# A change to a kernel

A Trainium2 kernel in raw Bass. Each change is traced through the code before it is run; then its result is given, and at the end why.

## The inputs

From the reference program:

~~~python
D_MODEL = 1024
BATCH = 1
SEQ = 512
DEPTH = 2
N_MIXERS = 2
HEAD_DIM_A = 64
DIL_GROUPS = ((128, 1), (512, 4), (2048, 16))
HEADS_PER_GROUP_A = 6
N_HEADS_A = HEADS_PER_GROUP_A * len(DIL_GROUPS)
WIDTH_A = N_HEADS_A * HEAD_DIM_A
N_BUCKETS = 32
T5_MAX_DISTANCE = 1024
N_HEADS_B = 16
QK_NOPE_DIM = 64
QK_ROPE_DIM = 32
V_HEAD_DIM = 64
Q_LORA_RANK = 256
KV_LORA_RANK = 128
WIDTH_B = N_HEADS_B * V_HEAD_DIM
IN_B = Q_LORA_RANK + KV_LORA_RANK + QK_ROPE_DIM + WIDTH_B
ROPE_THETA = 10000.0
Q_BLOCK = 128
DEPTH_A = (DEPTH + N_MIXERS - 1) // N_MIXERS
DEPTH_B = DEPTH // N_MIXERS
DEEPNORM_ALPHA = (2.0 * DEPTH) ** 0.25
DEEPNORM_BETA = (8.0 * DEPTH) ** -0.25
LN_EPS = 1e-5
RMS_EPS = 1e-6
NEG_INF = -1e30
N_META = 16
D_RNN = D_MODEL
LRU_HEADS = 16
LRU_HEAD_DIM = D_RNN // LRU_HEADS
CONV_A = 4
LRU_C = 8.0
D_CONV = D_MODEL
CONV_B = 3
N_GROUPS = 4
EXPERTS_PER_GROUP = 8
N_EXPERTS = N_GROUPS * EXPERTS_PER_GROUP
TOP_K = 2
D_EXPERT = D_MODEL // 2
BLK = 128
def setup_inputs(seed=0):
    out = dict(first_inputs(seed))
    for name, value in second_inputs(seed + 1).items():
        if name != "x":
            out[name + "_2"] = value
    return out
def setup_inputs(seed=0):
    import zlib
    import numpy as np
    out = dict(_drawn_inputs(seed))
    spreads = {}
    factors = {'c': 2.848,
     'rel_bias': 8.0,
     'ada_b': 8.0,
     'a_w_in': 4.845,
     'a_w_out': 6.33,
     'b_w_in': 2.958,
     'b_q_norm': 8.0,
     'b_w_uq': 8.0,
     'b_kv_norm': 8.0,
     'b_w_out': 2.967,
     'lru_conv_b_2': 3.353,
     'lru_b_a_2': 41.419,
     'lru_b_i_2': 21.352,
     'moe_b_group_2': 5.532,
     'moe_b_expert_2': 17.858}
    for name, (base, spread) in spreads.items():
        noise = np.random.default_rng([zlib.crc32(name.encode()), seed]).standard_normal(out[name].shape)
        drawn = base * np.exp(spread * noise) if base else spread * noise
        out[name] = __import__('jax').numpy.asarray(drawn.astype(out[name].dtype))
    for name, factor in factors.items():
        out[name] = (out[name] * factor).astype(out[name].dtype)
    return out
~~~

## The kernel

This version passes the check below. Parts that the changes do not touch are left out, as marked.

~~~python
# ... lines 1 to 3 stand in the diff
from concourse import mybir
F32 = mybir.dt.float32
BF16 = mybir.dt.bfloat16
I32 = mybir.dt.int32
U32 = mybir.dt.uint32
ALU = mybir.AluOpType
ACT = mybir.ActivationFunctionType
AX = mybir.AxisListType
P = 128
D = 1024
DC = D // P
S = 512
NT = S // P
META = 16
TM = META + S
GROUPS = 3
HPG = 6
HD = 64
WA = GROUPS * HPG * HD
GW = HPG * HD
# ... lines 24 to 33 left out
NE = 32
# ... lines 35 to 39 left out
HEAVY = 7
FIXED = 2
NBS = NE + HEAVY
NPR = (NBS + 1) // 2
NOVER = 16
NBLK = NBS + NOVER
EMPTY = 1 << 12
ALPHA = 4.0 ** 0.25
# ... lines 48 to 55 stand in the diff
    large = exact + (np.log(np.maximum(n, 1).astype(np.float32) / np.float32(exact)) / np.float32(np.log(1024 / exact))
                     * (half - exact)).astype(np.int32)
    return np.where(rel > 0, half, 0) + np.where(n < exact, n, np.minimum(large, half - 1))
def constants():
    d = 255 - np.arange(2 * 256)
    sel = np.zeros((NB + 1, GROUPS, 512), np.float32)
    for g, dil in enumerate(DILS):
# ... lines 63 to 69 left out
    heads = np.zeros((HPG, GC, P), np.float32)
# ... lines 71 to 74 left out
    ang = np.arange(S, dtype=np.float32)[:, None] * inv[None, :]
# ... lines 76 to 81 left out
def expert_stream(l):
    out = [("expert", l, (e, w)) for e in range(FIXED) for w in range(2)] + [("expert", l, (e, 2)) for e in range(FIXED)]
    for e in range(FIXED, NE):
        out += [("expert", l, (e, w)) for w in range(2)] + [("expert", l, (e - 1, 2))] * (e > FIXED)
    return out + [("expert", l, (NE - 1, 2))]
def plan_slabs():
    out = [("ada", 0, s) for s in FIRST_MODS]
    for g in range(GROUPS):
# ... lines 90 to 94 left out
    out += [("win_a", 0, (3, g)) for g in range(GROUPS)]
# ... lines 96 to 100 left out
    out += [("sc_in", 0, (t, h)) for h in range(2) for t in (1, 2, 0)] + [("sc_out", 0, s) for s in range(2)]
    out += expert_stream(1)
    return out
STREAM = plan_slabs()
# ... lines 105 to 115 stand in the diff
        prev.append(last.get(s))
        use.append(1 if prev[-1] is None else use[prev[-1]] + 1)
# ... lines 118 to 124 stand in the diff
               ("b_i", 8), ("lam", 8)):
    PROWS[_n] = _at
    _at += _k
NROWS = _at
# ... lines 129 to 134 left out
    return [NE - FIXED + s if s < FIXED else HEAVY_AT.index(s) if s in HEAVY_AT else next(light) for s in range(NE)]
RANK = expert_ranks()
def expert_blocks():
    return [(s, RANK[s] + min(RANK[s], HEAVY) + i) for s in range(NE) for i in range(1 + (RANK[s] < HEAVY))]
# ... lines 139 to 144 stand in the diff
    after = [[order[i - 1]] if i else [] for i in range(len(order))]
    if hold:
        after[1:4] = [], [order[0]], [order[1], order[2]]
    return after
# ... lines 149 to 180 left out
for _i, (_l, _s) in enumerate(LATE_MODS):
# ... lines 182 to 185 left out
for _g in range(2):
    FILL_A[33 + _g] += [f"negmax{_g}", f"den{_g}"]
JOBS = plan_jobs()
JOB = {n: i for i, n in enumerate(JOBS)}
assert len(JOB) == len(JOBS)
OUT = {n: i for i, n in enumerate(n for n in JOBS if n[:3] == "out")}
UNITS_A = [(0, 2 * c + i, n) for c in range(GC) for n in range(NT) for i in range(2)] + \
    [(g, h, None) for g in (1, 2) for h in range(HPG)]
# ... lines 194 to 199 left out
def build(nc, a, out):
    with ExitStack() as ctx:
        def sb(name, shape, dt=F32):
            return ctx.enter_context(nc.sbuf_tensor(name, shape, dt))
# ... lines 204 to 212 stand in the diff
        ones_h = sb("ones_h", [P, P], BF16)
        cols = sb("cols", [P, LN0 + LNROWS])
        csilu = sb("csilu", [P, 2, DC])
        fold1 = csilu
        mod = sb("mod", [P, 2, 24])
# ... lines 218 to 245 stand in the diff
        bias12 = [at(R0 + 11520 + 768 * g, HPG * P).rearrange("p (h j) -> p h j", j=P) for g in range(2)]
        scores_sb = [at(R0 + 13056 + 512 * i, 512) for i in range(3)]
        pt_a = [at(4608, 512), at(R0 + 14592, 512), lnp[:, 1, 0:512], lnp[:, 1, 512:D]]
        x_first = at(qkv_at[1], NT * D).rearrange("p (t d) -> p t d", d=D)
        q_g = [at(qkv_at[g % 2], GC * S).rearrange("p (c t) -> p c t", t=S) for g in range(GROUPS)]
        k_g = [at(qkv_at[g % 2] + 1536, GC * S).rearrange("p (c t) -> p c t", t=S) for g in range(GROUPS)]
        v_g = [at(qkv_at[g % 2] + 3072, NT * GW).rearrange("p (t f) -> p t f", f=GW) for g in range(GROUPS)]
        sg_a = at(qkv_at[1], 9 * S).rearrange("p (c t) -> p c t", t=S)
        rows_m = at(R0 + 9216, 3 * S).rearrange("p (g t) -> p g t", t=S)
        rows_d = at(R0 + 10752, 3 * S).rearrange("p (g t) -> p g t", t=S)
        rows_t = at(R0 + 12288, S)
        rows_s = at(R0 + 12800, S)
        vB = at(0, NT * D).rearrange("p (t f) -> p t f", f=D)
        sgB = at(R0, DC * S).rearrange("p (c t) -> p c t", t=S)
        qB = [at(R0 + 4096 + 512 * i, S) for i in range(4)]
        kB = [at(R0 + 8192 + 512 * i, S) for i in range(4)]
        q_swap = at(R0 + 10240, S)
        krB = at(R0 + 6144, S)
        latB = at(R0 + 6656, 3 * S).rearrange("p (c t) -> p c t", t=S)
        rot = at(R0 + 11264, 2 * S).rearrange("p (c t) -> p c t", t=S)
        tmp_b = [at(R0 + 12288, S), at(R0 + 12800, S)]
        pt_b = [at(4096, 512), at(R0 + 14592, 512), at(4608, 512), at(R0 + 10752, 512)]
        oT_b = HT[:, :, META:TM]
        yT = at(R0, DC * TM).rearrange("p (c t) -> p c t", t=TM)
        sT = at(R0 + 4224, 2 * TM).rearrange("p (c t) -> p c t", t=TM)
        gx = at(R0 + 5280, 2 * TM).rearrange("p (c t) -> p c t", t=TM)
        root = at(R0 + 6336, 2 * TM).rearrange("p (c t) -> p c t", t=TM)
        wa_bd = at(R0 + 7392, 4 * P).rearrange("p (t i f) -> p t i f", t=2, i=2)
        upad = at(R0 + 12672, TM + 3)
        tA = at(R0 + 13204, TM)
        tB = at(R0 + 13732, TM)
        xcs = [at(R0 + 8192 + TM * i, TM) for i in range(2)]
        NC_ = S + 2
# ... lines 279 to 295 stand in the diff
        tq = at(RT + 640, 5 * NE).rearrange("p (t n) -> p t n", n=NE)
        ohb = at(RT + 800, 80).bitcast(BF16).rearrange("p (t n) -> p t n", n=NE)
        g8 = at(RT + 880, 40).rearrange("p (t n) -> p t n", n=8)
        e8 = at(RT + 920, 40).rearrange("p (t n) -> p t n", n=8)
        gi8 = at(RT + 960, 40).bitcast(U32).rearrange("p (t n) -> p t n", n=8)
# ... lines 301 to 320 stand in the diff
        part_no = at(R0 + 15170, 1)
        ovf = at(RT + 1250, NOVER + 1)
        prow = at(R0, P)
        prow2 = at(R0 + 128, P)
        brow = at(R0 + 256, 1536).rearrange("p (g i) -> p g i", g=3)
        bsel = at(R0 + 1792, 1536).rearrange("p (g i) -> p g i", g=3)
# ... lines 327 to 333 stand in the diff
        bvec = dram("bias_vectors", [HPG, 3, 512])
        x1_d = dram("x1_rows", [S, D])
        h_d = [dram(f"h_rows{l}", [(TM, S)[l], D]) for l in range(2)]
        ya_d = [dram(f"assignment_rows{l}", [2 * (TM, S)[l], D]) for l in range(2)]
        ya_half = [y.rearrange("r (h d) -> (r h) d", h=2) for y in ya_d]
        slab_landed = [sem(f"slab_landed{i}") for i in range(SLABS)]
        proj_done = sem("proj_done")
        proj_free = [sem(f"proj_free{i}") for i in range(2)]
# ... lines 342 to 347 stand in the diff
        csilu_ready, mod_row, mod_sum = sem("csilu_ready"), sem("mod_row"), sem("mod_sum")
        diag_ready = sem("diag_ready")
        turned = sem("turned")
        turn_copied = [sem(f"turn_copied{h}") for h in range(2)]
# ... lines 352 to 355 left out
        factors_ready, yT_ready, silu_ready = sem("factors_ready"), sem("yT_ready"), sem("silu_ready")
# ... lines 357 to 363 left out
        route_ready = sem("route_ready")
        fac_in, fac_exp = sem("fac_in"), sem("fac_exp")
        s_ready, root_ready = sem("s_ready"), sem("root_ready")
        lam_a, lam_b = sem("lam_a"), sem("lam_b")
# ... lines 368 to 374 stand in the diff
        zg_ready, gate_done = sem("zg_ready"), sem("gate_done")
        yo_sent = [sem(f"yo_sent{i}") for i in range(2)]
        yin_in = [sem(f"yin_in{t}") for t in range(5)]
        alpha_done, scale_ready = sem("alpha_done"), sem("scale_ready")
        comb_done, squares_ready = sem("comb_done"), sem("squares_ready")
        ov = [{n: sem(f"over_{n}{l}") for n in ("w", "x", "xt", "xc", "g", "t", "z", "hs", "tg", "h", "y", "yo", "out")}
              for l in range(2)]
# ... lines 382 to 388 stand in the diff
            return slice(0, META) if tile == 4 else slice(META + P * tile, META + P * (tile + 1))
        def rows_of(tile):
            return META if tile == 4 else P
        LN_TILES = [(l, t) for l, ts in ((0, range(4)), (1, range(4)), (2, (4, 0, 1, 2, 3)), (3, (4, 0, 1, 2, 3)),
                                         (4, range(4)), (5, range(4))) for t in ts]
        LN = {k: i for i, k in enumerate(LN_TILES)}
# ... lines 395 to 398 left out
        COMBINED = {k: i for i, k in enumerate(k for k in LN_TILES if k[0] in (3, 5))}
        TURNED = {k: i for i, k in enumerate((k, t) for k in range(6) for t in (((4,) if 2 <= k <= 4 else ()) + (0, 1, 2, 3)))}
# ... lines 401 to 415 left out
        def pair_rows(j):
            return P if 2 * j + 1 < NBS else CAP
# ... lines 418 to 423 left out
        def backwards(ap):
            dims = [list(x) for x in ap.ap]
            step, n = dims[-1]
            return bass.AP(ap.tensor, ap.offset + step * (n - 1), dims[:-1] + [[-step, n]])
        def spread(ap, at_dim, n):
            dims = [list(x) for x in ap.ap]
# ... lines 430 to 443 left out
        def consumed(turn):
            kind, l, s = STREAM[turn]
            if kind == "expert":
                at_, w = s
                return (gate_done, gu_ready, y_ready)[w], NBS * l + BLOCKS_TO[at_]
            last = {
                "ada": lambda: f"mod{l}_{s}",
                "win_a": lambda: f"qkv{s[1]}_{(2, 5, 9)[s[0]]}" if s[0] < 3 else f"sgA_{3 * s[1] + 2}",
                "wout_a": lambda: "outA_3",
                "win_b": lambda: ("lat_3", "sgB_3", "sgB_7")[s],
                "ukv": lambda: "kn_15", "uq": lambda: "kn_15",
                "wout_b": lambda: "outB_3",
                "lru_in": lambda: f"{'ux' if s > 1 else 'uy'}_{3 + 4 * (s % 2)}",
                "lru_out": lambda: "outC_3",
                "sc_in": lambda: f"{('bg', 'cg', 'cv')[s[0]]}_{3 + 4 * s[1]}",
                "sc_out": lambda: "outD_3",
            }[kind]()
            return proj_done, JOB[last] + 1
        def source(kind, l, s):
# ... lines 463 to 472 left out
            if kind == "win_b":
                lo = (0, 416, 928)[s]
                return cols_(a["b_w_in"][0], lo, (416, 512, 512)[s])
            if kind == "ukv":
                return rows_(a["b_w_ukv"][0], 0, KVL)
            if kind == "uq":
                return rows_(a["b_w_uq"][0], 0, QL)
            if kind == "wout_b":
                return rows_(a["b_w_out"][0], 512 * s, 512)
            if kind == "lru_in":
                return cols_(a["lru_w_in_2"][0], 512 * s, 512)
            if kind == "lru_out":
                return rows_(a["lru_w_out_2"][0], 512 * s, 512)
            if kind == "sc_in":
                return cols_(a["sc_w_in_2"][0], D * s[0] + 512 * s[1], 512)
# ... lines 488 to 496 left out
        def expert_slab(turn, w):
            return shaped(turn, DC, FE) if w < 2 else shaped(turn, 2, 2 * D)
        def landed(eng, turn):
            eng.wait_ge(slab_landed[SLOT[turn]], 16 * USE[turn])
        @block.sync
        def _(sp):
            def dense(turn):
                if PREV[turn] is not None:
                    sp.wait_ge(*consumed(PREV[turn]))
                src = source(*STREAM[turn])
                sp.dma_start(shaped(turn, src.shape[1], src.shape[2]), src).then_inc(slab_landed[SLOT[turn]], 16)
            def experts(l):
                chosen, first = {}, TURN[("expert", l, (0, 0))]
                for _, _, (at_, w) in expert_stream(l):
                    turn = TURN[("expert", l, (at_, w))]
                    if (at_, w) == (FIXED, 0):
                        sp.wait_ge(order_ready, l + 1)
                    if at_ < FIXED:
                        chosen[at_] = at_
                    elif w == 0:
                        chosen[at_] = sp.value_load(order_i[RANK[at_]:RANK[at_] + 1, 0:1], min_val=0, max_val=NE - 1)
# ... lines 518 to 526 stand in the diff
                        dense(turn)
                o, base = ov[l], first + RING - 1
                sp.wait_ge(y_ready, NBS * (l + 1))
                sp.wait_ge(route_ready, l + 1)
                n_over = sp.value_load(over_i[0:1, NOVER:NOVER + 1], min_val=0, max_val=NOVER)
                with sp.If(n_over > 0):
                    for j in range(NOVER):
                        with sp.If(n_over > j):
                            if j:
                                sp.wait_ge(o["y"], j)
                            e = sp.value_load(over_i[0:1, j:j + 1], min_val=0, max_val=NE - 1)
                            for w in range(3):
                                sp.dma_start(expert_slab(base + w, w), expert_source(l, e, w)).then_inc(o["w"], 16)
                            sp.wait_ge(o["y"], j + 1)
                        with sp.Else():
                            sp.nop()
                with sp.Else():
                    sp.nop()
            load_params(sp, PARAMS[:5])
            e0, e1 = TURN[("expert", 0, (0, 0))], TURN[("expert", 1, (0, 0))]
            for turn in range(2):
                dense(turn)
            sp.dma_start(x_first, a["x"][0].rearrange("(t p) d -> p t d", p=P)).then_inc(x_in, 16)
# ... lines 550 to 552 left out
            for t in range(5):
                sp.wait_ge(yin_in[t], 16)
# ... lines 555 to 558 left out
        def _(pe):
            count = [0]
            def begin(name, ahead=0):
                n = count[0] + ahead
                assert JOBS[n] == name, (JOBS[n], name)
# ... lines 564 to 569 left out
            def product(dst, pairs):
                for i, (w, m) in enumerate(pairs):
# ... lines 572 to 929 left out
            pe.wait_ge(yT_ready, DC - 1)
# ... lines 931 to 933 left out
            pe.wait_ge(yT_ready, DC)
            out_and_turn(3, (4, 0, 1, 2, 3), lambda t, middle: token_major(f"outC_{t}", t, lambda k: yT[:, k, tokens(t)], parts_c, middle),
                         router(0), hold=True)
            def route(l):
# ... lines 938 to 945 left out
                end(product(b0[:, 0:NE], [(ones_h[0:NE, :], above[0:NE, :])]))
# ... lines 947 to 949 left out
                pe.matmul(b0[:, 0:NBLK], ones[0:1, :], empty_row, start=True, stop=False)
                for i in range(n):
                    r = rows_of(i // 2)
                    pe.wait_ge(hot_ready, (0, 10)[l] + i + 1)
                    ins = pe.matmul(b0[:, 0:NBLK], row_hot[0:r, i, :], block_hot[0:r, i, :], start=False, stop=i == n - 1)
                end(ins)
            def turn_rows(rows, n):
                for c in range(DC):
                    o = P * (c % 4)
                    ins = pe.transpose(ps[:, c // 4, o:o + n], rows[0:n, c:D:DC], ident[0:n, 0:n])
                return ins
# ... lines 961 to 970 left out
            def down(w, hidden, bank_):
                for k in range(FC):
                    for i in range(2):
                        o = D * (k % 2) + 512 * i
                        ins = pe.matmul(ps[CAP * i:CAP * (i + 1), bank_, :], hidden[:, k // 2, k % 2, :], w[:, k // 2, o:o + 512],
                                        start=k == 0, stop=k == FC - 1)
# ... lines 977 to 986 stand in the diff
                J = NPR * l + n // 2
                rows_t = xeT[J % 2][:, :, CAP * (n % 2):CAP * (n % 2 + 1)]
                pe.wait_ge(xet_copied, J + 1)
# ... lines 990 to 997 left out
            def block_turn(l, n):
                B = NBS * l + n
# ... lines 1000 to 1002 left out
                turn_hidden(hs[B % 2], 4 + B % 2).then_inc(tg_ready, 1)
            def block_out(l, n):
                B = NBS * l + n
                td = TURN[("expert", l, (BLOCKS[n][0], 2))]
# ... lines 1007 to 1010 left out
                down(expert_slab(td, 2), hb[B % 2], 6 + B % 2).then_inc(y_ready, 1)
            def over_blocks(l):
                o, base = ov[l], TURN[("expert", l, (0, 0))] + RING - 1
                pe.wait_ge(route_ready, l + 1)
                n_over = pe.value_load(over_i[0:1, NOVER:NOVER + 1], min_val=0, max_val=NOVER)
                with pe.If(n_over > 0):
                    for j in range(NOVER):
                        with pe.If(n_over > j):
                            pe.wait_ge(o["x"], 16 * (j + 1))
                            turn_rows(xe[0], CAP).then_inc(o["xt"], 1)
                            pe.wait_ge(o["xc"], DC * (j + 1))
                            pe.wait_ge(o["w"], 48 * (j + 1))
                            wide(expert_slab(base, 0), 0, xeT[0][:, :, 0:CAP], 2)
                            wide(expert_slab(base + 1, 1), 1, xeT[0][:, :, 0:CAP], 2).then_inc(o["g"], 1)
                            pe.wait_ge(o["hs"], j + 1)
                            turn_hidden(hs[0], 4).then_inc(o["tg"], 1)
                            pe.wait_ge(o["h"], j + 1)
                            down(expert_slab(base + 2, 2), hb[0], 6).then_inc(o["y"], 1)
                            pe.wait_ge(o["yo"], j + 1)
# ... lines 1030 to 1033 left out
            def experts(l):
# ... lines 1035 to 1047 left out
                pe.wait_ge(yo_ready, NBS * (l + 1))
# ... lines 1049 to 1051 left out
            HALVES = ((META - 2, META - 2 + 257), (META - 2 + 257, TM))
            first = [(f"{n}_0", t, shaped(t, DC, 512), slice(0, P), HALVES)
# ... lines 1054 to 1103 left out
        def _(act):
# ... lines 1105 to 1153 left out
            def sums(t):
                n = LN[(5, t)]
                x, o = X[:, t, :], 32 * (n % 2)
                act.wait_ge(comb_done, COMBINED[(5, t)] + 1)
# ... lines 1158 to 1164 left out
                act.activation(squared, x, ACT.Square, bias=spec[:, o + 1:o + 2], accum_out=spec[:, o + 2:o + 3]).then_inc(squares_ready, 1)
# ... lines 1166 to 1221 left out
            for u in range(NUA + 1):
                if u < NUA:
                    g, h, n = UNITS_A[u]
                    act.wait_ge(max_ready, u + 1)
                    sp = scores_sb[u % 3]
                    if g == 0:
                        w = P * (min(NT, n + 2) - max(0, n - 1))
                        act.activation(sp[:, 0:w], sp[:, 0:w], ACT.Exp, bias=negm[:, 0, n, h:h + 1],
                                       accum_out=den[:, 0, n, h:h + 1]).then_inc(probs_ready, 1)
# ... lines 1231 to 1248 left out
            act.activation(at(R0 + 9216, 3 * S)[0:HPG, :], at(R0 + 9216, 3 * S)[0:HPG, :], ACT.Exp).then_inc(fac_exp, 1)
# ... lines 1250 to 1290 left out
            def lru_decay(c):
                if c >= 2:
                    act.wait_ge(yT_ready, c - 1)
# ... lines 1294 to 1318 left out
            def xet_copy(l, j):
                J, n = NPR * l + j, pair_rows(j)
                act.wait_ge(xt_done, J + 1)
                if J >= 2:
                    act.wait_ge(gu_ready, NBS * l + max(0, 2 * j - 2))
# ... lines 1324 to 1330 left out
            def gate_tanh(B):
# ... lines 1332 to 1334 left out
                act.activation(zg[B % 2], ps[:, 2 + B % 2, 0:256], ACT.Tanh, scale=0.5).then_inc(tanh_ready, 1)
            def yo_copy(B):
# ... lines 1337 to 1339 left out
                act.activation(yo[B % 2], ps[:, 6 + B % 2, :], ACT.Copy).then_inc(yo_ready, 1)
            def experts(l):
# ... lines 1342 to 1355 left out
                with act.If(n_over > 0):
                    for j in range(NOVER):
                        with act.If(n_over > j):
                            act.wait_ge(o["xt"], j + 1)
                            for c in range(DC):
                                act.activation(xeT[0][:, c, 0:CAP], turned_pair(CAP)[:, c, :], ACT.Identity,
                                               scale=row_cols[:, l, 0, c:c + 1], bias=row_cols[:, l, 1, c:c + 1]).then_inc(o["xc"], 1)
                            act.wait_ge(o["g"], j + 1)
                            act.activation(zg[0], ps[:, 2, 0:256], ACT.Tanh, scale=0.5).then_inc(o["t"], 1)
# ... lines 1365 to 1369 left out
                            act.activation(yo[0], ps[:, 6, :], ACT.Copy).then_inc(o["yo"], 1)
# ... lines 1371 to 1395 left out
        def _(vec):
# ... lines 1397 to 1558 left out
            def scores_max_a(u):
# ... lines 1560 to 1565 left out
                b, sp = ps[:, 4 + u % 2, :], scores_sb[u % 3]
                if g == 0:
# ... lines 1568 to 1573 left out
                    vec.tensor_reduce(negm[:, 0, n, h:h + 1], sp[:, 0:w], AX.X, ALU.max, negate=True).then_inc(max_ready, 1)
                else:
# ... lines 1576 to 1578 left out
                    vec.tensor_reduce(negm[:, g, :, h], tiles4(sp), AX.X, ALU.max, negate=True).then_inc(max_ready, 1)
# ... lines 1580 to 1779 left out
            def lru_scan(c):
# ... lines 1781 to 1787 left out
                vec.scalar_tensor_tensor(yT[:, c, :], sT[:, c % 2, :], 0.25, yT[:, c, :], ALU.mult, ALU.mult).then_inc(yT_ready, 1)
# ... lines 1789 to 1810 left out
            def route(l):
# ... lines 1812 to 1830 left out
                vec.tensor_scalar(above[0:NE], key[0:NE], cnt[0:NE, 1, 0:1], None, ALU.is_lt).then_inc(above_ready, 1)
# ... lines 1832 to 1862 left out
                step(vec.tensor_copy(place, place_i))
                for i in range(2 * nt):
                    mark(vec.tensor_scalar(row_hot[:, i, :], column_no, place[:, i:i + 1], None, ALU.is_equal))
                    vec.tensor_scalar(block_hot[:, i, :], block_no, place[:, 10 + i:11 + i], assign_no[:, i:i + 1],
                                      ALU.is_equal, ALU.mult).then_inc(hot_ready, 1)
                vec.wait_ge(pg_exp, l + 1)
                step(vec.tensor_reduce(sm[:, 6, 0:nt], adr[:, 0:nt, 0:NG], AX.X, ALU.add))
                step(vec.scalar_tensor_tensor(sm[:, 7, 0:nt], sm[:, 5, 0:nt], 1.0, sm[:, 6, 0:nt], ALU.add, ALU.mult))
                step(vec.reciprocal(gates[:, 0, 0:nt], sm[:, 7, 0:nt]))
                mark(vec.tensor_tensor(gates[:, 1, 0:nt], gates[:, 0, 0:nt], sm[:, 5, 0:nt], ALU.mult))
                name = f"table{l}"
                done(vec, name)
                step(vec.tensor_copy(slot_tok, job_bank(name, NBLK)))
                lo, hi = slice(0, CAP), slice(CAP, P)
                vec.tensor_scalar(pair_tok[lo], slot_tok[lo, 0:NBS:2], 1, None, ALU.arith_shift_right).then_inc(tok_ready, 1)
                vec.tensor_scalar(pair_tok[hi, 0:NBS // 2], slot_tok[hi, 1:NBS:2], 1, None, ALU.arith_shift_right).then_inc(tok_ready, 1)
                free(vec.tensor_copy(emptied, job_bank(name, NBLK)), name)
                taken(vec, name)
                vec.tensor_scalar(half_id, emptied, 2.0, upper[:, 0:1], ALU.mult, ALU.add).then_inc(tok_ready, 1)
                vec.tensor_scalar(slot_tok[lo, NBS:NBLK], slot_tok[lo, NBS:NBLK], 1, None, ALU.arith_shift_right).then_inc(tok_ready, 1)
                step(vec.tensor_tensor(ovt, spread(cnt[0:1, 2, :], 1, NOVER), spread(expert_of[0:1, 0:NOVER], 2, NE), ALU.is_le))
                mark(vec.tensor_copy(ovf[0:1, NOVER:NOVER + 1], cnt[0:1, 2, NE - 1:NE]))
                step(vec.tensor_reduce(ovf[0:1, 0:NOVER], ovt, AX.X, ALU.add))
                step(vec.tensor_scalar(ovf[0:1, 0:NOVER], ovf[0:1, 0:NOVER], float(NE - 1), None, ALU.min))
# ... lines 1887 to 1889 left out
            def hidden(B):
                vec.wait_ge(tanh_ready, B + 1)
                z, b = zg[B % 2], 2 + B % 2
# ... lines 1893 to 1896 left out
                vec.scalar_tensor_tensor(hs[B % 2], z, 0.5, ps[:, b, 256:512], ALU.mult, ALU.mult).then_inc(hs_ready, 1)
            def hidden_copy(B):
# ... lines 1899 to 1901 left out
                vec.tensor_copy(hb[B % 2], turned_hidden(4 + B % 2)).then_inc(hb_ready, 1)
            def experts(l):
                vec.wait_ge(row_cols_in, 64)
                first_rows(l)
# ... lines 1906 to 1913 stand in the diff
                with vec.If(n_over > 0):
                    for j in range(NOVER):
                        with vec.If(n_over > j):
                            vec.wait_ge(o["t"], j + 1)
                            vec.scalar_tensor_tensor(zg[0], zg[0], 1.0, ps[:, 2, 0:256], ALU.add, ALU.mult).then_inc(o["z"], 1)
                            vec.wait_ge(o["z"], j + 1)
                            vec.scalar_tensor_tensor(hs[0], zg[0], 0.5, ps[:, 2, 256:512], ALU.mult, ALU.mult).then_inc(o["hs"], 1)
                            vec.wait_ge(o["tg"], j + 1)
                            vec.tensor_copy(hb[0], turned_hidden(4)).then_inc(o["h"], 1)
# ... lines 1923 to 1926 left out
            def alpha(l, t):
                r, x = rows_of(t), X[0:rows_of(t), t, :]
                vec.wait_ge(h_out, 16 * (5 if l == 0 else 9))
                vec.wait_ge(lnp_in, 32 * (3 + 2 * l))
                step(vec.scalar_tensor_tensor(x, x, ALPHA, lnp[0:r, 0, :], ALU.mult, ALU.mult))
                vec.scalar_tensor_tensor(x, lnp[0:r, 1, :], ALPHA, x, ALU.mult, ALU.add).then_inc(alpha_done, 1)
            def first_rows(l):
                vec.wait_ge(xt_done, NPR * l + 1)
                for c in range(DC // 2, DC):
                    ins = vec.tensor_scalar(xeT[NPR * l % 2][:, c, :], turned_pair(P)[:, c, :], row_cols[:, l, 0, c:c + 1],
                                            row_cols[:, l, 1, c:c + 1], ALU.mult, ALU.add)
# ... lines 1938 to 1940 left out
            def combine(l, t, between=None):
                n = COMBINED[(3 + 2 * l, t)]
                r = rows_of(t)
                x, y = X[0:r, t, :], yin[t][0:r]
                vec.wait_ge(alpha_done, 5 if l == 0 else 9)
                vec.wait_ge(yin_in[t], 16 * (l + 1))
                mark(vec.scalar_tensor_tensor(x, y[:, 0, :], gates[0:r, 0, t:t + 1], x, ALU.mult, ALU.add))
# ... lines 1948 to 1950 left out
                vec.scalar_tensor_tensor(x, y[:, 1, :], gates[0:r, 1, t:t + 1], x, ALU.mult, ALU.add).then_inc(comb_done, 1)
                vec.wait_ge(comb_done, n + 1)
# ... lines 1953 to 1957 left out
            def summed(t):
                o = 32 * (LN[(5, t)] % 2)
                vec.wait_ge(squares_ready, t + 1)
                vec.tensor_scalar(spec[:, o + 14:o + 15], spec[:, o + 2:o + 3], 1.0 / D, LN_EPS, ALU.mult, ALU.add).then_inc(var_ready, 1)
# ... lines 1962 to 2001 left out
        def _(pool):
# ... lines 2003 to 2034 left out
            pool.dma_start(bvec, brow[0:HPG, :, :]).then_inc(bvec_out, 16)
            pool.wait_ge(bvec_out, 16)
            pool.dma_start(bias0, bass.AP(bvec.tensor, 0, [[1, P], [1536, HPG], [1, 384]])).then_inc(toep_in, 16)
            for g in (1, 2):
                pool.dma_start(bias12[g - 1], bass.AP(bvec.tensor, 512 * g + P, [[1, P], [1536, HPG], [1, P]])).then_inc(toep_in, 16)
            LNP = [(a["ln_g"][0], a["ln_b"][0]), (a["ln_g"][1], a["ln_b"][1])] + [
                (a["ln_g_2"][l, i], a["ln_b_2"][l, i]) for l in range(2) for i in range(2)]
            def load_lnp(l):
                for i in range(2):
                    v = LNP[l][i]
                    pool.dma_start(lnp[:, i, :], bass.AP(v.tensor, v.offset, [[0, P], [1, D]])).then_inc(lnp_in, 16)
# ... lines 2046 to 2058 left out
            pool.dma_start(X[:, 0:NT, :], a["x"][0].rearrange("(t p) d -> p t d", p=P)).then_inc(x_back, 16)
            pool.wait_ge(factors_ready, 1)
            pool.wait_ge(lnp_in, 32)
            for t in range(NT):
                affine(0, t)
                pool.dma_start(x1_d[P * t:P * (t + 1), :], X[:, t, :]).then_inc(x1_out, 16)
# ... lines 2065 to 2076 left out
            pool.dma_start(X[:, 0:NT, :], x1_d.rearrange("(t p) d -> p t d", p=P)).then_inc(x1_back, 16)
            pool.dma_start(meta_x[0:META, :], a["meta_tokens_2"]).then_inc(meta_in, 16)
# ... lines 2079 to 2092 left out
            load_lnp(2)
            for c in range(2, DC):
                load_bd(c)
            pool.wait_ge(yT_ready, DC)
# ... lines 2097 to 2100 left out
            for at_, pattern, first in ((block_no[:, 0:FIXED], [[1, FIXED]], NBS - FIXED),
                                        (fives[:, :, 0:2], [[2, HEAVY], [1, 2]], 0),
                                        (fives[:, :, 2:5], [[3, HEAVY], [1, 3]], 2 * HEAVY),
                                        (block_no[:, FIXED + 5 * HEAVY:NBS], [[1, lights - 3 * HEAVY]], 5 * HEAVY),
                                        (block_no[:, NBS:NBLK], [[1, NOVER]], NBS)):
                pool.iota(at_, pattern=pattern, base=first, channel_multiplier=0, allow_small_or_imprecise_dtypes=True)\
# ... lines 2107 to 2112 left out
            for l in range(2):
                for i, v in enumerate((a["ln_g_2"][l, 0], a["ln_b_2"][l, 0])):
                    pool.dma_start(row_cols[:, l, i, :], v.rearrange("(p c) -> p c", c=DC)).then_inc(row_cols_in, 16)
                pool.dma_start(rw[:, l, :, 0:NG], a["moe_w_group_2"][l].rearrange("(c p) n -> p c n", p=P)).then_inc(rw_in, 16)
                pool.dma_start(rw[:, l, :, NG:36], a["moe_w_expert_2"][l].rearrange("(c p) n -> p c n", p=P)).then_inc(rw_in, 16)
                vg, ve = a["moe_b_group_2"][l], a["moe_b_expert_2"][l]
                pool.dma_start(rb[:, l, 0:NG], bass.AP(vg.tensor, vg.offset, [[0, P], [1, NG]])).then_inc(rw_in, 16)
                pool.dma_start(rb[:, l, NG:36], bass.AP(ve.tensor, ve.offset, [[0, P], [1, NE]])).then_inc(rw_in, 16)
            def rows_out(l, t):
                r0 = P * t
                pool.wait_ge(normed, 2 * LN[(2 + 2 * l, t)] + 2)
                pool.dma_start(h_d[l][r0:r0 + rows_of(t), :], X[0:rows_of(t), t, :]).then_inc(h_out, 16)
            def gather_rows(l, rows, to):
                return pool.indirect_dma_start(out=to, out_offset=None, in_=h_d[l],
                                               in_offset=bass.IndirectOffsetOnAxis(ap=rows, axis=0),
                                               bounds_check=(TM if l == 0 else S) - 1, oob_is_err=False)
            def scatter_rows(l, column, of):
                return pool.indirect_dma_start(out=ya_half[l],
                                               out_offset=bass.IndirectOffsetOnAxis(ap=half_id[:, column:column + 1], axis=0),
# ... lines 2132 to 2140 stand in the diff
                scatter_rows(l, n, yo[B % 2]).then_inc(yo_sent[B % 2], 16)
# ... lines 2142 to 2159 stand in the diff
                pool.wait_ge(route_ready, l + 1)
                n_over = pool.value_load(over_i[0:1, NOVER:NOVER + 1], min_val=0, max_val=NOVER)
                with pool.If(n_over > 0):
                    for j in range(NOVER):
                        with pool.If(n_over > j):
                            gather_rows(l, slot_tok[0:CAP, NBS + j:NBS + j + 1], xe[0][0:CAP]).then_inc(o["x"], 16)
                            pool.wait_ge(o["yo"], j + 1)
                            scatter_rows(l, NBS + j, yo[0]).then_inc(o["out"], 16)
# ... lines 2168 to 2170 left out
                with pool.Else():
                    pool.nop()
            def combined(l, order):
                for t in order:
# ... lines 2175 to 2180 stand in the diff
                        affine(3, t)
                    else:
                        for h in range(2):
                            pool.wait_ge(ln_done, LN_DONE[(5, 0)] + 2 * t + h)
                            pool.dma_start(out[0, P * t:P * (t + 1), 512 * h:512 * h + 512], X[:, t, 512 * h:512 * h + 512])\
# ... lines 2186 to 2190 left out
            load_lnp(4)
# ... lines 2192 to 2201 left out
def kernel(**inputs):
    import numpy as _np
    import concourse.bacc as _bacc
    from concourse import mybir as _mybir
    from concourse.bass_utils import run_bass_kernel_spmd as _run
# ... lines 2207 to 2210 left out
    for name, value in given.items():
        v = _np.ascontiguousarray(value)
        arrays[f"in_{name}_dram"] = v
        aps[name] = nc.dram_tensor(f"in_{name}_dram", v.shape, _mybir.dt.from_np(v.dtype), kind="ExternalInput").ap()
    out = nc.dram_tensor("out_0_dram", (1, S, D), F32, kind="ExternalOutput").ap()
# ... lines 2216 to 2218 left out
~~~

## The check

Each version is built for the chip and then run in the instruction-level simulator with its race detector on. The run must end, and the outputs must be finite and agree with the reference within bounds. A version can fail by a data race, a semaphore race, a deadlock, NaN or inf, wrong values, a read of memory that it has not written, or a refusal by the build. The simulator fills memory that was never written with NaN and refuses most reads of bytes that still belong to an earlier tile.

## Change 1, to the kernel above

~~~diff
--- before.py
+++ after.py
@@ -1,3 +1,4 @@
+from collections import deque
 from contextlib import ExitStack
 import numpy as np
 import concourse.bass as bass
@@ -48,8 +49,10 @@
 LN_EPS = 1e-5
 RMS_EPS = 1e-6
 RING = 6
-SLABS = 8
+SLABS = 9
 SLAB = 4096
+LENT = 8
+LAST_LENT = 24
 def bucket(rel):
     half, exact = NB // 2, NB // 4
     n = np.abs(rel)
@@ -105,11 +108,14 @@
 TURN = {k: n for n, k in enumerate(STREAM)}
 def place_slabs():
     slot, use, prev, last, ring_at = [], [], [], {}, 0
-    for n, (kind, l, _) in enumerate(STREAM):
+    for n, (kind, l, at_) in enumerate(STREAM):
         if kind == "expert":
-            i = n - TURN[("expert", l, (0, 0))]
-            cycle = [(ring_at + j) % RING for j in range(RING)] + list(range(RING, SLABS))
-            s = cycle[i % SLABS]
+            if n == TURN[("expert", l, (0, 0))]:
+                cycle = deque([(ring_at + j) % RING for j in range(RING)] + list(range(RING, SLABS)))
+            if cycle[0] == LENT and l == 0 and at_[0] > LAST_LENT:
+                cycle.popleft()
+            s = cycle[0]
+            cycle.rotate(-1)
         else:
             s, ring_at = ring_at, (ring_at + 1) % RING
         slot.append(s)
@@ -118,7 +124,6 @@
         last[s] = n
     return slot, use, prev
 SLOT, USE, PREV = place_slabs()
-assert 3 * NE % SLABS == 0
 PROWS = {}
 _at = 0
 for _n, _k in (("c", 8), ("ada_b", 48), ("qn", 2), ("kvn", 1), ("conv_w", 32), ("conv_b", 8), ("b_a", 8),
@@ -139,6 +144,7 @@
 BLOCKS = expert_blocks()
 assert [c for _, c in BLOCKS] == [NBS - FIXED + i for i in range(FIXED)] + [c for g in range(HEAVY) for c in (
     2 * g, 2 * g + 1, *range(2 * HEAVY + 3 * g, 2 * HEAVY + 3 * g + 3))] + list(range(5 * HEAVY, NBS - FIXED))
+LENT_BACK = sum(s <= LAST_LENT for s, _ in BLOCKS)
 BLOCKS_TO = [sum(s <= t for s, _ in BLOCKS) for t in range(NE)]
 assert len(BLOCKS) == NBS and sorted(c for _, c in BLOCKS) == list(range(NBS))
 def routers_after(order, hold):
@@ -204,9 +210,9 @@
         def sem(name):
             return ctx.enter_context(nc.semaphore(name))
         ring = sb("ring", [P, RING * SLAB])
-        arena = sb("arena", [P, 24576])
+        arena = sb("arena", [P, 25600])
         lnp = sb("lnp", [P, 2, D])
-        gate_b = sb("gate_b", [P, D])
+        gate_b = arena[:, 5120:6144]
         ident = sb("ident", [P, P])
         ones = sb("ones", [P, P])
         before = sb("before", [P, P], BF16)
@@ -218,28 +224,29 @@
         lamc = sb("lamc", [P, 4, DC])
         half_b = sb("half_b", [P, 2, DC])
         spec = sb("spec", [P, 64])
-        expert_of = arena[:, 24528:24560]
+        expert_of = arena[:, 25552:25584]
         group_of = sb("group_of", [P, NE])
         negm = sb("negm", [P, GROUPS, NT, HPG])
-        den = arena[:, 24448:24448 + GROUPS * NT * HPG].rearrange("p (g t h) -> p g t h", g=GROUPS, t=NT)
+        den = arena[:, 25472:25472 + GROUPS * NT * HPG].rearrange("p (g t h) -> p g t h", g=GROUPS, t=NT)
         nmax = sb("nmax", [P, 8])
         dsum = sb("dsum", [P, 8])
-        slot_tok = arena[:, 23760:23760 + NBLK].bitcast(I32)
-        half_id = arena[:, 23824:23824 + NBLK].bitcast(I32)
-        pair_tok = arena[:, 23880:23880 + NPR].bitcast(I32)
-        row_cols = arena[:, 23900:23900 + 4 * DC].rearrange("p (l i c) -> p l i c", l=2, i=2)
+        slot_tok = arena[:, 24784:24784 + NBLK].bitcast(I32)
+        half_id = arena[:, 24848:24848 + NBLK].bitcast(I32)
+        pair_tok = arena[:, 24904:24904 + NPR].bitcast(I32)
+        row_cols = arena[:, 24924:24924 + 4 * DC].rearrange("p (l i c) -> p l i c", l=2, i=2)
         key_bias = sb("key_bias", [P, NE])
         upper = sb("upper", [P, 1])
         empty_row = negm[0:1].rearrange("p g t h -> p (g t h)")[:, 0:NBLK]
         order_i = mod[0:NE].rearrange("p l n -> p (l n)")[:, 0:1].bitcast(I32)
         over_i = sb("over_i", [1, NOVER + 1], I32)
-        gates = arena[:, 24560:24570].rearrange("p (k t) -> p k t", k=2)
+        gates = arena[:, 25584:25594].rearrange("p (k t) -> p k t", k=2)
         ps = ctx.enter_context(nc.psum_tensor("ps", [P, 8, 512], F32))
         def at(o, n):
             return arena[:, o:o + n]
         X = at(0, 5 * D).rearrange("p (t d) -> p t d", d=D)
-        HT = at(5120, DC * TM).rearrange("p (c t) -> p c t", t=TM)
-        R0 = 9344
+        HT = at(6144, DC * TM).rearrange("p (c t) -> p c t", t=TM)
+        R0 = 10368
+        M0 = R0 + 1920
         qkv_at = [0, R0 + 4608]
         oT_a = at(R0, 9 * S).rearrange("p (c t) -> p c t", t=S)
         bias0 = at(R0 + 9216, HPG * 384).rearrange("p (h j) -> p h j", j=384)
@@ -279,17 +286,17 @@
         zT = at(R0, DC * S).rearrange("p (c t) -> p c t", t=S)
         zpad = [at(R0 + 4224 + 528 * i, NC_) for i in range(2)]
         cgs = [at(R0 + 5280 + 528 * i, NC_) for i in range(2)]
-        xe = [at(R0 + D * i, D) for i in range(3)]
-        xeT = [at(R0 + 4096 + 1024 * i, 1024).rearrange("p (c t) -> p c t", t=P) for i in range(2)]
-        zg = [at(R0 + 3072 + 256 * i, 256) for i in range(2)]
-        hs = [at(R0 + 3584 + 256 * i, 256) for i in range(2)]
-        hb = [at(R0 + 6144 + 256 * i, 256).rearrange("p (c h t) -> p h c t", c=2, h=2) for i in range(2)]
-        yo = [at(R0 + 7168 + 512 * i, 512) for i in range(2)]
+        xe = [at(M0 + D * i, D) for i in range(2)]
+        xeT = [at(M0 + 2048 + 1024 * i, 1024).rearrange("p (c t) -> p c t", t=P) for i in range(2)]
+        zg = [at(M0 + 4096 + 256 * i, 256) for i in range(2)]
+        hs = [at(M0 + 4608 + 256 * i, 256) for i in range(2)]
+        hb = [at(M0 + 5120 + 256 * i, 256).rearrange("p (c h t) -> p h c t", c=2, h=2) for i in range(2)]
+        yo = [at(M0 + 5632 + 512 * i, 512) for i in range(2)]
         yin = [at(R0 + 2 * D * i, 2 * D).rearrange("p (k d) -> p k d", k=2) for i in range(5)]
-        rw = at(R0 + 12288, 2 * DC * 36).rearrange("p (l c n) -> p l c n", l=2, c=DC)
-        rb = at(R0 + 12864, 72).rearrange("p (l n) -> p l n", l=2)
-        lg = at(R0 + 12936, 5 * 40).rearrange("p (t n) -> p t n", n=40)
-        RT = R0 + 13136
+        rw = at(R0 + 12672, 2 * DC * 36).rearrange("p (l c n) -> p l c n", l=2, c=DC)
+        rb = at(R0 + 13248, 72).rearrange("p (l n) -> p l n", l=2)
+        lg = at(R0 + 13320, 5 * 40).rearrange("p (t n) -> p t n", n=40)
+        RT = M0 + 4224
         elm = at(RT, 5 * NE).rearrange("p (t n) -> p t n", n=NE)
         oh = at(RT + 160, 10 * NE).rearrange("p (k t n) -> p k t n", k=2, n=NE)
         adr = at(RT + 480, 5 * NE).rearrange("p (t n) -> p t n", n=NE)
@@ -301,20 +308,20 @@
         ei8 = at(RT + 1000, 40).bitcast(U32).rearrange("p (t n) -> p t n", n=8)
         sm = at(RT + 1040, 80).rearrange("p (n t) -> p n t", t=5)
         cnt = at(RT + 1120, 4 * NE).rearrange("p (n e) -> p n e", e=NE)
-        key, key_col, heavy, base_of, need, over_at = (at(23936 + NE * i, NE) for i in range(6))
-        need_i = at(23936 + NE * 6, NE).bitcast(I32)
-        full = at(24160, NE)
-        above = at(24160 + NE, NE // 2).bitcast(BF16)
-        slot_i = at(24160 + 2 * NE, 10).bitcast(I32)
-        place_i = at(24160 + 3 * NE, 20).bitcast(I32)
-        rank = at(24160 + 4 * NE, NE)
-        slot_of = at(R0 + 20, 10).rearrange("p (t k) -> p t k", k=2)
+        key, key_col, heavy, base_of, need, over_at = (at(24960 + NE * i, NE) for i in range(6))
+        need_i = at(24960 + NE * 6, NE).bitcast(I32)
+        full = at(25184, NE)
+        above = at(25184 + NE, NE // 2).bitcast(BF16)
+        slot_i = at(25184 + 2 * NE, 10).bitcast(I32)
+        place_i = at(25184 + 3 * NE, 20).bitcast(I32)
+        rank = at(25184 + 4 * NE, NE)
+        slot_of = at(M0 + 20, 10).rearrange("p (t k) -> p t k", k=2)
         place = at(R0, 10 * 2)
-        picked = at(R0 + 32, 2 * 5 * NE).rearrange("p (k t n) -> p k t n", k=2, n=NE)
-        emptied = at(R0 + 7168, NBLK)
-        row_hot = at(R0 + 576, 10 * P).rearrange("p (i r) -> p i r", r=P)
-        block_hot = at(R0 + 1856, 10 * NBLK).rearrange("p (i b) -> p i b", b=NBLK)
-        ovt = at(R0 + 6656, NOVER * NE)[0:1].rearrange("p (j e) -> p j e", e=NE)
+        picked = at(M0 + 32, 2 * 5 * NE).rearrange("p (k t n) -> p k t n", k=2, n=NE)
+        emptied = at(M0 + 6400, NBLK)
+        row_hot = at(M0 + 576, 10 * P).rearrange("p (i r) -> p i r", r=P)
+        block_hot = at(M0 + 1856, 10 * NBLK).rearrange("p (i b) -> p i b", b=NBLK)
+        ovt = at(M0 + 5632, NOVER * NE)[0:1].rearrange("p (j e) -> p j e", e=NE)
         column_no = at(R0 + 14976, P)
         block_no = at(R0 + 15104, NBLK)
         assign_no = at(R0 + 15160, 10)
@@ -327,7 +334,7 @@
         relb = at(R0 + 3328, 18)
         hsel = lnp[0:HPG, 0, 0:GC * P].rearrange("p (c f) -> p c f", f=P)
         meta_x = X[:, 4, :]
-        squared = at(5120, D)
+        squared = at(6144, D)
         mod_rows = [at(512 * i, 512) for i in range(4)]
         def dram(name, shape, dt=F32):
             return nc.dram_tensor(name, shape, dt, kind="Internal").ap()
@@ -342,6 +349,7 @@
         prow_set, prow_in = sem("prow_set"), sem("prow_in")
         consts_in, numbers_set, hot_ready = sem("consts_in"), sem("numbers_set"), sem("hot_ready")
         rot_in = sem("rot_in")
+        meta_back = sem("meta_back")
         x_in, meta_in, x_back, x1_out, x1_back = (sem(n) for n in ("x_in", "meta_in", "x_back", "x1_out", "x1_back"))
         pool_own, pool_set = sem("pool_own"), sem("pool_set")
         vec_own, act_own = sem("vec_own"), sem("act_own")
@@ -368,7 +376,7 @@
         rw_in, h_out = sem("rw_in"), sem("h_out")
         pg_in, pg_exp, onehot_ready, tok_ready = (sem(n) for n in ("pg_in", "pg_exp", "onehot_ready", "tok_ready"))
         order_ready, above_ready = sem("order_ready"), sem("above_ready")
-        xe_landed = [sem(f"xe_landed{i}") for i in range(3)]
+        xe_landed = [sem(f"xe_landed{i}") for i in range(2)]
         xt_done, xet_copied, xet_half = sem("xt_done"), sem("xet_copied"), sem("xet_half")
         gu_ready, tanh_ready, hs_ready, tg_ready, hb_ready, y_ready, yo_ready = (
             sem(n) for n in ("gu_ready", "tanh_ready", "hs_ready", "tg_ready", "hb_ready", "y_ready", "yo_ready"))
@@ -382,7 +390,7 @@
         out_sent = sem("out_sent")
         def slab(turn):
             s = SLOT[turn]
-            return ring[:, s * SLAB:(s + 1) * SLAB] if s < RING else at((5120, R0 + 8192)[s - RING], SLAB)
+            return ring[:, s * SLAB:(s + 1) * SLAB] if s < RING else at((R0 + 8576, 8192, 4096)[s - RING], SLAB)
         def bank(name):
             return 2 * (JOB[name] % 2)
         def tokens(tile):
@@ -518,9 +526,12 @@
                     if PREV[turn] is not None:
                         sp.wait_ge(*consumed(PREV[turn]))
                     if turn == first + RING:
+                        sp.wait_ge(*((yT_ready, DC) if l == 0 else (comb_done, COMBINED[(3, 3)] + 1)))
+                    if turn == first + RING + 1:
                         done(sp, f"router{l}_3")
-                    if turn == first + RING + 1:
-                        sp.wait_ge(*((yT_ready, DC) if l == 0 else (comb_done, COMBINED[(3, 3)] + 1)))
+                    if turn == first + RING + 2:
+                        sp.wait_ge(h_out, 16 * (5 if l == 0 else 9))
+                        sp.wait_ge(xe_landed[NPR * l % 2], 16 * (NPR * l // 2 + 1))
                     sp.dma_start(expert_slab(turn, w), expert_source(l, chosen[at_], w)).then_inc(slab_landed[SLOT[turn]], 16)
                 if l == 0:
                     for turn in range(first + 3 * NE, first + 3 * NE + 2):
@@ -977,10 +988,10 @@
                 return ins
             def turn_pair(l, j):
                 J = NPR * l + j
-                pe.wait_ge(xe_landed[J % 3], 16 * (J // 3 + 1))
+                pe.wait_ge(xe_landed[J % 2], 16 * (J // 2 + 1))
                 if J:
                     pe.wait_ge(xet_copied, J)
-                turn_rows(xe[J % 3], pair_rows(j)).then_inc(xt_done, 1)
+                turn_rows(xe[J % 2], pair_rows(j)).then_inc(xt_done, 1)
             def block_in(l, n):
                 B = NBS * l + n
                 tg, tu = (TURN[("expert", l, (BLOCKS[n][0], w))] for w in range(2))
@@ -1906,8 +1917,11 @@
                 for n in range(NBS):
                     hidden(NBS * l + n)
                     hidden_copy(NBS * l + n)
-                    if 1 <= n < (6 if l == 0 else 5):
+                    if 1 <= n < 5:
                         alpha(l, n - 1)
+                    if l == 0 and n == LENT_BACK + 3:
+                        vec.wait_ge(meta_back, 16)
+                        alpha(0, 4)
                 o = ov[l]
                 n_over = vec.value_load(over_i[0:1, NOVER:NOVER + 1], min_val=0, max_val=NOVER)
                 vec.wait_ge(y_ready, NBS * (l + 1))
@@ -2132,9 +2146,9 @@
                                                in_=of, in_offset=None, bounds_check=4 * (TM if l == 0 else S) - 1, oob_is_err=False)
             def gather(l, j):
                 J, n = NPR * l + j, pair_rows(j)
-                if J >= 3:
-                    pool.wait_ge(xt_done, J - 2)
-                gather_rows(l, pair_tok[0:n, j:j + 1], xe[J % 3][0:n]).then_inc(xe_landed[J % 3], 16)
+                if J >= 2:
+                    pool.wait_ge(xt_done, J - 1)
+                gather_rows(l, pair_tok[0:n, j:j + 1], xe[J % 2][0:n]).then_inc(xe_landed[J % 2], 16)
             def scatter(l, n):
                 B = NBS * l + n
                 pool.wait_ge(yo_ready, B + 1)
@@ -2142,18 +2156,21 @@
             def experts(l):
                 pool.wait_ge(tok_ready, 4 * l + 2)
                 pool.wait_ge(h_out, 16 * (5 if l == 0 else 9))
-                for j in range(3):
+                for j in range(2):
                     gather(l, j)
                 pool.wait_ge(tok_ready, 4 * l + 4)
+                gather(l, 2)
                 gather(l, 3)
-                gather(l, 4)
                 for n in range(NBS):
                     scatter(l, n)
-                    if n % 2 and (n + 9) // 2 < NPR:
-                        gather(l, (n + 9) // 2)
-                    if n == 10:
-                        pool.wait_ge(alpha_done, 5 if l == 0 else 9)
-                        load_lnp(3 + 2 * l)
+                    if n % 2 and (n + 7) // 2 < NPR:
+                        gather(l, (n + 7) // 2)
+                    if l == 0 and n == LENT_BACK:
+                        pool.wait_ge(*consumed(max(t for t in range(len(STREAM)) if SLOT[t] == LENT and STREAM[t][1] == 0)))
+                        pool.dma_start(X[0:META, 4, :], h_d[0][S:TM, :]).then_inc(meta_back, 16)
+                    if l == 1 and n == NBS - 2:
+                        pool.wait_ge(alpha_done, 9)
+                        load_lnp(5)
                 for par in range(2):
                     pool.wait_ge(yo_sent[par], SENT(l, par))
                 o = ov[l]
@@ -2175,6 +2192,9 @@
                     r = rows_of(t)
                     pool.dma_start(yin[t][0:r], ya_d[l][2 * P * t:2 * P * t + 2 * r, :].rearrange("(p k) d -> p k d", k=2))\
                         .then_inc(yin_in[t], 16)
+                if l == 0:
+                    pool.wait_ge(alpha_done, 5)
+                    load_lnp(3)
                 pool.wait_ge(lnp_in, 32 * (4 + 2 * l))
                 for t in order:
                     if l == 0:
~~~

### Trace

1. Hunks in order.
- `deque` import.
- SLABS 8→9, with LENT=8 and LAST_LENT=24.
- `place_slabs` rotates a deque and drops slot 8 late in layer 0. The divisibility assert is removed.
- LENT_BACK is added.
- The arena grows to 25600, and `gate_b` moves into 5120:6144.
- The arena tail names shift by 1024. HT goes to 6144, R0 to 10368, and M0 = R0+1920 = 12288.
- MoE scratch is rebased to M0, with xe down to two buffers. rw, rb, lg and RT move.
- Routing scratch moves to M0, while `place = at(R0, 10 * 2)` stays as a context line.
- `squared` goes to 6144. `meta_back` is new, and `xe_landed` has two entries.
- Arena slabs sit at R0+8576, 8192 and 4096.
- SP gates for turns first+6, +7 and +8 change.
- `turn_pair` and `gather` use J % 2.
- alpha(0,4) is delayed.
- Pool reloads the meta rows, and the lnp loads move.

2. Space. The arena gains 1024 floats and `gate_b` loses its own 1024, so the SBUF total is unchanged. HT spans 6144 + 8·528 = 10368, exactly R0. The last tail name is `gates`, 25584 to 25594, inside 25600. `expert_of` is 25552 to 25584, and `den` is 25472 to 25544. The tail shift is uniform and the build has room.

3. Slab extents. Slot 6 is 18944 to 23040, that is R0+8576 to R0+12672, and rw begins at R0+12672. Slot 7 is 8192 to 12288: the end of HT (to 10368), then R0 to R0+1920. Slot 8 is 4096 to 8192: X tile 4, gate_b and the start of HT. M0 = 12288 is the first float after slot 7. MoE scratch ends with yo[1] at M0+6144+512 = M0+6656 = R0+8576, so it meets slot 6 exactly. These extents are disjoint.

4. Slot order by hand. In layer 0 the cycle is six ring slots, then 6, 7, 8. The stream opens (0,0),(0,1),(1,0),(1,1),(0,2),(1,2), turns first to first+5. Turn first+6 is (2,0), slot 6. Turn first+7 is (2,1), slot 7. Turn first+8 is (3,0), slot 8. Later layer-0 turns with at_ > 24 skip slot 8 through `popleft`, after which eight slots rotate. USE and PREV come from `last`, so semaphore counts follow the placement. The removed assert guarded only the modulo form.

5. Overflow slabs: base = first+5 gives a ring slot, slot 6 and slot 7, all of expert size and disjoint. The dense prefetch after the stream uses ring positions. In layer 1 the cycle is rebuilt at the first expert turn, so slot 8 returns there.

6. Gate of slot 6: it waits `(yT_ready, DC)` in layer 0, or the last combine in layer 1. R0+8576 on held xcs, upad and tA in layer 0, all consumed by the last yT, and yin in layer 1. It also follows `order_ready`. Nothing in MoE scratch reaches into it.

7. Gate of slot 7: `done(sp, f"router{l}_3")`. Does that cover everything in 8192 to 12288? The HT part is read by the router matmuls, so it is covered. For R0 to R0+1920, the users in this phase matter. `slot_of`, `picked`, `row_hot` and `block_hot` are at M0+20, M0+32, M0+576 and M0+1856, outside. `place` is at R0, floats 10368 to 10388, inside slot 7 at its floats 2176 to 2196.

8. When is `place` live? vec.route runs after the router results: above → left-out lines → `step(vec.tensor_copy(place, place_i))`. Then for i in 0..9, layer 0, it reads `place[:, i:i + 1]` and `place[:, 10 + i:11 + i]` as pointer scalars for row_hot and block_hot. So the write and twenty reads come well after router{l}_3.

9. Could another wait hold turn first+7 until then? SP order before it: `order_ready, l + 1` at (2,0), `consumed(PREV)` (none in layer 0 for a first use of slot 7), the yT gate at first+6, then the router gate. In layer 1 PREV is a layer-0 expert read, long finished. Only `order_ready` stands late enough to matter. Its increment is in left-out lines. What it publishes is `order_i`, the experts by rank, which needs only the rank from `above`. The table matmuls take row_hot and block_hot, a different product, published by `tok_ready`. SP waits for `route_ready` only after the whole stream. `h_out` and `xe_landed` are waited for one turn later, at first+8, and do not protect first+7.

10. So after `order_ready` SP issues slots 6 and 7 while Vector still computes slot_of, place_i and place. The slot 7 DMA writes all 128 partitions of 8192 to 12288, including 10368 to 10388, and no semaphore orders it with the copy into `place` or its reads. The Trainium skill says a DMA's landing is known only by its completion semaphore, and Vector waits on none here. If the DMA lands late, place holds weights. If early, Vector corrupts the (2,1) weights. Both directions lack an edge.

11. Slot 8: it waits `h_out` at 16·5, so X tile 4 is stored, and `xe_landed[NPR * l % 2]`. In layer 0, J=0 gives 16. In layer 1, J=20 gives xe_landed[0] at 16·11, the eleventh even gather. That gather follows `tok_ready`, so the table and HT are finished. This late wait suits slot 8.

12. M0 overlaps: zg/hs/hb cover RT (M0+4224 to M0+5491), and yo covers `ovt` and `emptied` (M0+6400, 55 wide). hb and hs are written by Vector after route. ACT writes zg after gu_ready, which needs `first_rows` on Vector, also after route. yo needs y_ready, which needs hb_ready. Gathers into xe over row_hot follow `table`. These close.

13. Gathers: J≥2 waits `xt_done, J - 1`, so xe[J%2] has been transposed by pair J−2. Preload is 0,1 then 2,3; n=1 issues 4, n=3 issues 5. Gather 2 needs xt_done 1, which PE reaches with nothing more from Pool than gather 0, already issued. With n=31, gather 19 is issued, and NPR = 20 completes. There is no cycle.

14. Meta: at n = LENT_BACK Pool waits for the last slot-8 use in layer 0, whose expert is at most 24, then reloads X tile 4. Vector waits `meta_back` at n = LENT_BACK+3, after hidden of three further blocks. Pool's scatter of block LENT_BACK needs yo_ready LENT_BACK+1, below what Vector has supplied. The 16 rows come from h_d[0][512:528], whose stores passed h_out. load_lnp(3) then waits alpha_done 5. This closes.

15. Weighing: the slot 7 load against `place` is the fault. The one reservation is the unseen `order_ready` increment, which would hide it only if placed after the hot loop. The data it publishes points to earlier. The race detector would report it in layer 0 before values matter; wrong values rank second. Forecast: a data race on arena floats 10368 to 10388.

Verdict before the run: it fails with a data race (chance of passing: 8 in 100).

### Result

The version failed with a data race.

~~~text
RaceCondition: Single-core race (core 0)
WRITE(arena) without proper synchronization with prior op WRITE(arena) that updates slab_landed7 to 16, but this WRITE only waited on slab_landed7 >= 0. The prior op is SDMA packets on HWDGE queue of SP (qSPDynamicHW) engines 0,1,2,3,4,5,6,7,8,9,10,11,12,13,14,15 (#53 on engine 0).
Prior Instruction I-161 :  SP DMACopy wait:S[proj_done]>=173 out=[dt.float32@arena_set+8192:[[25600, 128], [1, 4096]], R64[SP_bcreg0_lo:SP_bcreg0_hi]] in=[dt.float32@in_moe_w_up_2_dram_set:R[SP_tmp_157][[4096, 128], [1, 4096]], R64[SP_bcreg0_lo:SP_bcreg0_hi]] queue=qSPDynamicHW mode=Copy oob_is_err=True cce_op=AluOpType.bypass single_packet=False ant_dge_precooked=True  update:S[slab_landed7]+=16
Current Instruction I-16917 : DVE TensorCopy wait:S[vec_own]>=514 out=[dt.float32@arena_set+10368:[[25600, 128], [1, 20]]] in=[dt.int32@arena_set+25280:[[25600, 128], [1, 20]]]  update:S[vec_own]++1
~~~

## Trying a fix

Steps 7 to 10 found this fault. The DMA of I-161, gated only by proj_done >= 173, fills arena floats 8192 to 12287; the TensorCopy I-16917 writes `place`, 20 floats at 10368, without a wait on slab_landed7. Moving `place` to M0, beside `slot_of`, leaves slot 7.

~~~diff
--- before.py
+++ after.py
@@ -317,5 +317,5 @@
         rank = at(25184 + 4 * NE, NE)
         slot_of = at(M0 + 20, 10).rearrange("p (t k) -> p t k", k=2)
-        place = at(R0, 10 * 2)
+        place = at(M0, 10 * 2)
         picked = at(M0 + 32, 2 * 5 * NE).rearrange("p (k t n) -> p k t n", k=2, n=NE)
         emptied = at(M0 + 6400, NBLK)
~~~

At M0 = 12288, `place` takes floats 12288 to 12307, after slot 7 and before `slot_of` at 12308. It again shares the front of xe[0], as in the passing version; the gathers wait for `tok_ready`, which follows the table built from row_hot and block_hot. The arena total is unchanged. The remaining risk is a second fault hidden by the first, in the later meta reload, the two xe buffers or the moved routing scratch. Chance of passing: 77 in 100.

The patched version passed the check.

The pass confirms that moving `place` cures the reported race; it tests no other hunk alone, and the patched version was not run on a chip. The patch adds no wait and gives up no overlap or part of the change. Holding turn first+7 for `tok_ready` would be another place, at the price of a later load. "gated only by proj_done >= 173" is too narrow: SP's earlier waits, `order_ready` and at first+6 `yT_ready`, also precede that load.

## Why change 1 failed

The rule is in the message: two writes to the same floats need an order between them. The DMA page of the Trainium skill agrees: only the full completion count means that the data has landed.

In the kernel before the change, `place` stood at the same R0 expression, but R0 was 9344. Slot 6 ended at 9216 and slot 7 began at R0+8192, so no slab covered it.

A chip could be harmed too (not run): a landing between the copy and the last read of `place` puts weights into the scalars that Vector reads, and a landing before the copy leaves twenty floats per partition of the up weights overwritten.

The trace in hindsight. The forecast was right, and for the real cause. Steps 7 to 10 decided it.

Step 6 is too wide for slot 6 in "R0+8576 on held xcs, upad and tA": slot 6 ends at R0+12672, where `upad` begins, and `tA` begins at R0+13204. Of the three only `xcs` (R0+8192 to R0+9248) reaches into it.

Step 9 rested on left-out lines for the place of the `order_ready` increment. The result settles that doubt: it did not order the load with the copy. Step 9 also has `row_hot` and `block_hot` published by `tok_ready`: the printed lines publish them by `hot_ready`, and `tok_ready` comes after the table made from them. The pass of the patched version shows that the simulator found no further fault in the slot 8, gather and meta changes of steps 11 to 14.

To carry over. When a change gives a prefetched slab a new range and rebases the scratch around it, list every view that still uses the old base, context lines included. Compare each view's range and last use with the wait that gates the slab's load.
